# A change to a kernel

A Trainium2 kernel in raw Bass for eight cores. Each change is traced through the code before it is run; then its result is given, and at the end why.

## The inputs

From the reference program:

~~~python
D_MODEL = 1024
BATCH = 8
SEQ = 2048
DEPTH = 2
DEC_BATCH = 128
DEC_SEQ = 1
PAST_LEN = 16384
N_MIXERS = 2
N_RET_LAYERS = (DEPTH + 1) // 2
N_MLP_LAYERS = DEPTH // 2
RET_HEADS = 4
RET_DK = D_MODEL // RET_HEADS
RET_DV = 2 * RET_DK
RET_QKW = RET_HEADS * RET_DK
RET_VW = RET_HEADS * RET_DV
RET_CHUNK = 128
ROPE_BASE = 10000.0
MLP_WIDTH = 2 * D_MODEL
MLP_GROUPS = 8
MLP_GW = MLP_WIDTH // MLP_GROUPS
MLP_CHUNK = 128
ALPHA = (2 * DEPTH) ** 0.25
BETA = (8 * DEPTH) ** -0.25
LN_EPS = 1e-5
def setup_inputs(seed: int = 0) -> dict:
    key = jax.random.key(seed)
    ks = jax.random.split(key, 16)
    f32 = jnp.float32
    x_prompt = jax.random.normal(ks[0], (BATCH, SEQ, D_MODEL), f32)
    x_sample = jax.random.normal(ks[1], (DEC_BATCH, DEC_SEQ, D_MODEL), f32)
    state_ret = 0.05 * jax.random.normal(ks[2], (N_RET_LAYERS, DEC_BATCH, RET_HEADS, RET_DK, RET_DV), f32)
    ln_gain = 1.0 + 0.01 * jax.random.normal(ks[3], (DEPTH, D_MODEL), f32)
    ln_bias = 0.01 * jax.random.normal(ks[4], (DEPTH, D_MODEL), f32)
    ret_scale = jnp.concatenate([
        jnp.full((2 * RET_QKW,), D_MODEL ** -0.5, f32),
        jnp.full((RET_VW,), BETA * D_MODEL ** -0.5, f32),
        jnp.full((RET_VW,), D_MODEL ** -0.5, f32)])
    w_in_ret = jax.random.normal(ks[5], (N_RET_LAYERS, D_MODEL, 2 * RET_QKW + 2 * RET_VW), f32) * ret_scale
    gn_gain_ret = 1.0 + 0.01 * jax.random.normal(ks[6], (N_RET_LAYERS, RET_VW), f32)
    w_out_ret = BETA * RET_VW ** -0.5 * jax.random.normal(ks[7], (N_RET_LAYERS, RET_VW, D_MODEL), f32)
    mlp_scale = jnp.concatenate([
        jnp.full((MLP_WIDTH,), BETA * D_MODEL ** -0.5, f32),
        jnp.full((2 * MLP_WIDTH,), D_MODEL ** -0.5, f32)])
    w_in_mlp = jax.random.normal(ks[8], (N_MLP_LAYERS, D_MODEL, 3 * MLP_WIDTH), f32) * mlp_scale
    ln_gain_mlp = 1.0 + 0.01 * jax.random.normal(ks[9], (N_MLP_LAYERS, MLP_WIDTH), f32)
    ln_bias_mlp = 0.01 * jax.random.normal(ks[10], (N_MLP_LAYERS, MLP_WIDTH), f32)
    w_spatial = MLP_CHUNK ** -0.5 * jax.random.normal(ks[11], (N_MLP_LAYERS, MLP_GROUPS, MLP_CHUNK, MLP_CHUNK), f32)
    b_spatial = 1.0 + 0.01 * jax.random.normal(ks[12], (N_MLP_LAYERS, MLP_GROUPS, MLP_CHUNK), f32)
    w_out_mlp = BETA * MLP_WIDTH ** -0.5 * jax.random.normal(ks[13], (N_MLP_LAYERS, MLP_WIDTH, D_MODEL), f32)
    return {'x_prompt': x_prompt, 'x_sample': x_sample, 'state_ret': state_ret,
            'ln_gain': ln_gain, 'ln_bias': ln_bias,
            'w_in_ret': w_in_ret, 'gn_gain_ret': gn_gain_ret, 'w_out_ret': w_out_ret,
            'w_in_mlp': w_in_mlp, 'ln_gain_mlp': ln_gain_mlp, 'ln_bias_mlp': ln_bias_mlp,
            'w_spatial': w_spatial, 'b_spatial': b_spatial, 'w_out_mlp': w_out_mlp}
~~~

## The kernel

This version passes the check below. Parts that the changes do not touch are left out, as marked.

~~~python
import math
from contextlib import ExitStack
import numpy as np
import concourse.bass as bass
import concourse.mybir as mybir
from concourse.bass_utils import run_bass_kernel_spmd
F32 = mybir.dt.float32
BF16 = mybir.dt.bfloat16
AF = mybir.ActivationFunctionType
ALU = mybir.AluOpType
T = 2048
D = 1024
H = 4
TB = 512
NB = T // TB
NCH = TB // 128
NU = H * NB
NG = NU * NCH
NS = 16
# ... lines 20 to 23 left out
def _consts():
# ... lines 25 to 28 left out
    c['ident'] = np.eye(128, dtype=f32)
# ... lines 30 to 44 left out
    c['cs_s'] = np.ascontiguousarray(np.broadcast_to(np.cos(angs).astype(f32)[None, :], (NS, 128)))
    c['sn_s'] = np.ascontiguousarray(np.broadcast_to(np.sin(angs).astype(f32)[None, :], (NS, 128)))
# ... lines 47 to 50 left out
    c['dk16'] = (np.eye(NS, dtype=f32) / 16.0)
# ... lines 52 to 54 left out
CONST_SHAPES = {
    'ident': [128, 128], 'mask16': [128, 512], 'kdec16': [128, 4], 'crossb': [128, 512],
    'cosT': [128, T], 'sinT': [128, T], 'cs_s': [NS, 128], 'sn_s': [NS, 128], 'causal': [128, 128],
    'dmask': [128, NS * NS], 'dk16': [NS, NS],
}
IN_SHAPES = {
    'x': [T, D], 'xT': [NB, 128, 8, TB], 'xs': [NS, D], 'xsT': [128, 8, NS], 'st': [NS, H, 256, 512],
    'w1': [16, 128, 4096], 'w2': [16, 128, 4096],
    'ln_gain': [2, D], 'ln_bias': [2, D], 'gncol': [128, 16], 'glcol': [128, 16], 'blcol': [128, 16],
    'lgm': [1, 2048], 'lbm': [1, 2048], 'wsT': [128, 1024], 'bsp': [1, 1024], 'ws00': [1, 8], 'bs0': [1, 8],
# ... lines 65 to 68 left out
def build_program(gl, g1):
    nc = bass.Bass("TRN2", target_bir_lowering=False)
    di = {}
    for n, s in list(IN_SHAPES.items()) + list(CONST_SHAPES.items()):
        di[n] = nc.dram_tensor(n, s, F32, kind="ExternalInput").ap()
    do = {n: nc.dram_tensor(n, s, F32, kind="ExternalOutput").ap() for n, s in OUT_SHAPES.items()}
    gscr = nc.dram_tensor("gscr", [16, 128, 16, 128], BF16).ap()
    x1scr = nc.dram_tensor("x1scr", [16, 128, D], F32).ap()
    with ExitStack() as es:
# ... lines 78 to 82 left out
        XT = at("XT", at0, [128, NB, 8, TB], BF16)
        slab0 = at0 + 32768
        slab = [at(f"slab{i}", slab0 + i * 8192, [128, 4096], BF16) for i in range(6)]
        col = [slab[i][:].rearrange("p (i k n) -> p i k n", i=4, k=8) for i in range(6)]
        row8 = [v3(slab[i][:], 8) for i in range(6)]
        row4 = [v3(slab[i][:], 4) for i in range(6)]
        p0 = slab0 + 6 * 8192
        c0 = p0 + 28672
        identb = at("identb", c0, [128, 128], BF16)
# ... lines 92 to 125 left out
        on = [at(f"on{i}", a0 + 27136 + 2048 * i, [128, 512], F32) for i in range(2)]
# ... lines 127 to 131 left out
        csn = at("csn", b0, [NS, 256], F32)
        dk16 = at("dk16", b0 + 1024, [NS, 16], F32)
# ... lines 134 to 152 left out
        YT = at("YT", a0 + 43008, [128, 16, 1024], BF16)
# ... lines 154 to 163 left out
        wb8 = at("wb8", a0 + 94464, [NS, 16], F32)
# ... lines 165 to 170 left out
        cst_ld = sem("cst_ld")
        id_ld = sem("id_ld")
        xT_ld = [sem(f"xT_ld{b}") for b in range(NB)]
        q0_ld = [sem(f"q0_ld{i}") for i in range(4)]
        slab_ld = [sem(f"slab_ld{i}") for i in range(6)]
# ... lines 176 to 185 left out
        sc_ld = sem("sc_ld")
# ... lines 187 to 270 left out
        def slab_need(i):
            if i == 0:
                return None
            return slab_ld[i % 6], 16 * (i // 6 + (0 if i % 6 == 0 else 1))
        ugs = []
        for hf in range(2):
# ... lines 277 to 322 left out
        def tensor_program(pe):
# ... lines 324 to 334 left out
            def transposes(bk, src, n, np_, full):
                pv = v3(bankb[bk][:, 0:n * np_], n)
                for i in range(n):
                    ins = pe.transpose(pv[:, i, :], src[0:np_, i * 128:(i + 1) * 128], identb[:np_, :np_])
                ins.then_inc(full, 1)
            def proj(n, i):
# ... lines 341 to 343 left out
                if h == 0 and i == 0:
                    pe.wait_ge(xT_ld[b], 32 if b == 0 else 16)
                if b == 0 and h == 0 and i < 4:
                    pe.wait_ge(q0_ld[i], 16)
                elif b == 0 and i == 0:
                    need(slab_need(s))
                elif b == 0 and i == 4:
                    need(slab_need(s + 1))
                for k in range(8):
                    if i < 4:
                        ins = pe.matmul(pt, col[s % 6][:, i, k, :], XT[:, b, k, :], start=(k == 0), stop=(k == 7))
                    else:
                        ins = pe.matmul(pt, XT[:, b, k, (i - 4) * 128:(i - 3) * 128], row8[(s + 1) % 6][:, k, :],
                                        start=(k == 0), stop=(k == 7))
                ins.then_inc(pj_full, 1)
            def gate(g):
                h, b, c = g // 16, g // 4 % 4, g % 4
                pt = take(('sg', g), next_bank('ring', RING))
                if g % 16 == 0:
                    need(slab_need(3 * h + 2))
                for k in range(8):
                    ins = pe.matmul(pt, XT[:, b, k, c * 128:(c + 1) * 128], row8[(3 * h + 2) % 6][:, k, :], start=(k == 0), stop=(k == 7))
                ins.then_inc(sg_full, 1)
            def scores(g):
                m, c = divmod(g, 4)
                par, cs = m % 2, slice(c * 128, (c + 1) * 128)
                pt = take(('sc', g), X)
                if c == 0:
                    pe.wait_ge(rope_pool, 4 * m + 4)
                for dt in range(2):
# ... lines 374 to 379 stand in the diff
            def update(g):
                m, c = divmod(g, 4)
                p0, p1 = take(('pu', g), X), take(('pu', g), Y)
                pe.wait_ge(kd_act, g + 1)
                pe.wait_ge(vh_act, g + 1)
                pe.matmul(p0, kd[g % 2][:, 0:128], vh[m % 2][:, c, :], start=True, stop=True)
                pe.matmul(p1, kd[g % 2][:, 128:256], vh[m % 2][:, c, :], start=True, stop=True).then_inc(pu_full, 1)
            def ret_out(g):
                m, c = divmod(g, 4)
                pt = take(('po', g), PO)
                first = g % 16 == 0
                pe.wait_ge(sc_dve, g + 1)
                ins = pe.matmul(pt, scb[g % 2][:], vh[m % 2][:, c, :], start=True, stop=first)
                if not first:
                    pe.wait_ge(qs_pool, n_qs(g))
                    pe.wait_ge(sbf_act, n_sbf(g - 1))
                    for dt in range(2):
                        ins = pe.matmul(pt, qs[g % 2][:, dt, :], Sbf[(g - 1) % 2][:, dt, :], start=False, stop=(dt == 1))
                ins.then_inc(po_full, 1)
            def gated(g):
                take(('gT', g), Z)
                pe.wait_ge(gt_pool, g + 1)
                transposes(Z, gt[g % 2], 4, 128, gT_full)
            def sample_proj(i, w, src):
                pt = take(('sp', i), next_bank('ring', RING))
                for k in range(8):
                    ins = pe.matmul(pt[0:NS, :], XTs[:, k, :], w(k), start=(k == 0), stop=(k == 7))
# ... lines 407 to 437 left out
                pe.wait_ge(sgt_pool, h + 1)
                transposes(Z, gts[:, h * 512:(h + 1) * 512], 4, NS, strn_full)
            def out_proj(k, nh, banks):
                tc = k % 16
                pt = take(('o', k, nh), next_bank('ring', banks))
                if k < 16:
                    if nh == 0:
                        pe.wait_ge(gi_ld[k % 3], 16 * (k // 3 + 1))
                    src, cs, s = gTi[k % 3], slice(0, 128), 12
                else:
                    src, cs, s = YT, slice(tc % 8 * 128, tc % 8 * 128 + 128), 28 + 16 * (tc // 8)
                for t in range(16):
                    if k % 8 == 0 and nh == 0 and t % 4 == 0 and k != 8:
                        need(slab_need(s + t // 4))
                    if k >= 16 and k % 8 == 0 and nh == 0:
                        hf = k // 8 - 2
                        pe.wait_ge(yt_pool, ugq[(hf, t // 4, t % 4, 1)] + 1)
                    ins = pe.matmul(pt, src[:, t, cs], row4[(s + t // 4) % 6][:, t % 4, nh * 512:(nh + 1) * 512],
                                    start=(t == 0), stop=(t == 15))
                ins.then_inc(o_full, 1)
            def flush(tc):
                take(('fl', tc), Z)
                pe.wait_ge(xb_act, tc + 1)
                transposes(Z, xb[tc % 2], 8, 128, fl_full)
            def sample_out(i, src, s, banks):
                pt = take(('sy', i), next_bank('ring', banks))
                for t in range(16):
# ... lines 465 to 471 stand in the diff
                    if g >= 0:
                        scores(g)
                        gate(g)
                        update(g)
                    if n < NU:
                        proj(n, order(n)[2 * c])
                    else:
                        out_proj(c, 0, RING)
                    if g >= 0:
                        outer(g)
# ... lines 482 to 490 stand in the diff
                    if n == NU and c > 0:
                        flush(c - 1)
                    if n < NU:
                        proj(n, order(n)[2 * c + 1])
                    else:
                        out_proj(c, 1, RING)
                    if g > 0:
                        gated(g - 1)
            for tc in range(4, 16):
                if tc == 4:
                    read_out(NG - 1)
                if tc == 6:
                    sample_gated(3)
                if tc == 8:
                    pe.wait_ge(strn_dve, strn_no[('g', 3)] + 1)
                    for i in range(2):
                        sample_out(i, gTs, 12, RING + (PO,))
                if tc == 11:
                    take(('strn', 'x', 0), Z)
                    pe.wait_ge(sxb_act, 1)
                    transposes(Z, xsb, 8, NS, strn_full)
                if tc == 12:
                    pe.wait_ge(ones_pool, 1)
                    pe.wait_ge(set_dve, 1)
                    for i in range(2):
                        pt = take(('set', i), (X, Y)[i])
                        pe.matmul(pt, onesb[:], wsTb[:, i * 4:(i + 1) * 4, :].rearrange("p a b -> p (a b)"),
# ... lines 518 to 523 left out
            for hf in range(2):
                for s in range(4):
                    sl = 16 + 16 * hf + s
                    need(slab_need(sl))
                    for j in range(8):
# ... lines 529 to 534 left out
                        for k in range(8):
                            ins = pe.matmul(pt, XT[:, tc // 4, k, tc % 4 * 128:tc % 4 * 128 + 128], row8[sl % 6][:, k, :],
# ... lines 537 to 553 left out
                for u in ugs:
# ... lines 555 to 558 left out
                    for kind, sl, full in (('u', su, u_full), ('g', sgl, g_full)):
                        pt = take((kind,) + u, next_bank('ug', (0, 1, 2, 3)))
                        if t == 0 and bl == 0:
                            need(slab_need(sl))
                        for k in range(8):
                            if t < 4:
                                ins = pe.matmul(pt, col[sl % 6][:, t, k, :], XT[:, 2 * hf + bl, k, :], start=(k == 0), stop=(k == 7))
                            else:
                                ins = pe.matmul(pt[0:NS, :], XTs[:, k, :], col[sl % 6][:, :, k, :], start=(k == 0), stop=(k == 7))
                        ins.then_inc(full, 1)
                    if late is not None:
                        mix(late)
                    late = u if t < 4 else None
                    if t == 3 and bl == 1 and fg > 0 and hf == 1:
                        take(('strn', 'y', fg - 1), Z)
                        pe.wait_ge(yt_pool, ugq[(1, fg - 1, 4, 0)] + 1)
                        transposes(Z, ysb[:, (fg - 1) * 512:fg * 512], 4, NS, strn_full)
                if late is not None:
                    mix(late)
                for j in range(8):
                    k = 16 + 8 * hf + j
                    if hf == 1 and j == 1:
                        take(('strn', 'y', 3), Z)
                        pe.wait_ge(yt_pool, len(ugs))
                        transposes(Z, ysb[:, 1536:2048], 4, NS, strn_full)
                    if hf == 1 and j == 2:
                        pe.wait_ge(strn_dve, strn_no[('y', 3)] + 1)
                        for i in range(2, 4):
                            sample_out(i, yTs, 44, (0, 1, 2, 3))
# ... lines 588 to 596 stand in the diff
            def gate(g):
                act.wait_ge(sg_full, g + 1)
                if g >= 3:
                    act.wait_ge(gt_pool, g - 2)
                act.activation(sg[g % 3][:], bank[home[('sg', g)]], AF.Silu).then_inc(sg_act, 1)
            def state(g):
                if g % 16 == 15:
                    return
                act.wait_ge(s_dve, g + 1)
                if g >= 2:
                    act.wait_ge(po_full, g)
                act.activation(Sbf[g % 2][:], S32[g // 16][:], AF.Copy).then_inc(sbf_act, 1)
            def values(n, i):
                act.wait_ge(pj_full, n_pj(n, i))
                if n >= 2:
                    act.wait_ge(po_full, 4 * (n - 1))
                act.activation(vh[n % 2][:, i - 4, :], bank[home[('pj', n, i)]], AF.Copy).then_inc(vh_act, 1)
            def sample_state(w):
                h, u = divmod(w, NS)
                act.wait_ge(ss_dve, w + 1)
                act.dma_start(out=do['ss'][u, h].rearrange("(dt p) e -> p dt e", p=128), in_=stu[w % 4][:]).then_inc(st_st[w % 4], 16)
                if w >= 2:
                    act.wait_ge(spos_full, w - 1)
                act.activation(s1b[w % 2][:], stu[w % 4][:], AF.Copy).then_inc(s1_act, 1)
            def normal(g):
                act.wait_ge(rstd_pool, g + 1)
                if g >= 2:
                    act.wait_ge(gt_pool, g - 1)
                act.activation(on[g % 2][:], bank[PO], AF.Identity, scale=mvt[g % 4][:, 2:3], bias=mvt[g % 4][:, 3:4]).then_inc(on_act, 1)
            def sample_in(h):
                for k in range(3):
                    i = 3 * h + k
                    act.wait_ge(sp_full, i + 1)
                    src = bank[home[('sp', i)]][0:NS, :]
                    if k == 0:
                        if h > 0:
                            act.wait_ge(qkb_dve, h)
                        act.activation(sqk[:], src, AF.Copy).then_inc(sp_act, 1)
                    elif k == 1:
                        if h >= 2:
                            act.wait_ge(su_full, NS * (h - 1))
                        act.activation(vsb[h % 2][:], src, AF.Copy).then_inc(sp_act, 1)
                    else:
                        if h >= 2:
                            act.wait_ge(sgt_pool, h - 1)
                        act.activation(ssg[h % 2][:], src, AF.Silu).then_inc(sp_act, 1)
            def sample_normal(h):
                act.wait_ge(srstd_pool, h + 1)
                if h > 0:
                    act.wait_ge(sgt_pool, h)
                act.activation(son[:], bank[SPOS][0:NS, :], AF.Identity, scale=smvt[:, 2:3], bias=smvt[:, 3:4]).then_inc(son_act, 1)
            def x1_bf16(k):
                act.wait_ge(ln_dve, k + 1)
                if k >= 2:
                    act.wait_ge(fl_full, k - 1)
                act.activation(xb[k % 2][:], R[k % 4][:], AF.Copy).then_inc(xb_act, 1)
            def x1_T(tc):
                act.wait_ge(fl_full, tc + 1)
                b, c = divmod(tc, 4)
                act.activation(XT[:, b, :, c * 128:(c + 1) * 128], v3(bankb[Z], 8), AF.Copy).then_inc(fl_act, 1)
            for n in range(NU + 1):
                for c in range(NCH):
                    g = 4 * (n - 1) + c
                    ia, ib = order(min(n, NU - 1))[2 * c:2 * c + 2]
                    if g >= 0:
                        keys(g)
                        if g > 0:
                            normal(g - 1)
                        gate(g)
                        state(g)
                    if n % 4 == 1 and n > 4 and c == 1:
                        sample_normal(n // 4 - 1)
                    if n < NU and ia >= 4:
# ... lines 670 to 676 stand in the diff
                    if n == NU and c > 0:
                        x1_bf16(c - 1)
                        x1_T(c - 1)
            normal(NG - 1)
            for tc in range(4, 16):
                x1_bf16(tc - 1)
                if tc == 5:
                    sample_normal(3)
                if tc == 10:
                    act.wait_ge(sln_dve, 1)
                    act.activation(xsb[:], Rs[:], AF.Copy).then_inc(sxb_act, 1)
                x1_T(tc - 1)
            x1_bf16(15)
            for hf in range(2):
                for s in range(4):
                    for j in range(8):
                        if hf == 0 and s == 0 and j == 2:
                            x1_T(15)
                        i = 32 * hf + 8 * s + j
                        act.wait_ge(v_full, i + 1)
                        if 8 * s + j >= 3:
                            act.wait_ge(gv_dve, i - 2)
                        elif hf == 1:
                            act.wait_ge(yt_pool, 32)
                        act.activation(gelu[i % 3][:], bank[home[('v', hf, s, j)]], AF.Gelu).then_inc(gv_act, 1)
                    if hf == 1:
                        act.wait_ge(sp_full, 13 + s)
# ... lines 704 to 706 left out
                        act.activation(gvs[:, s * 512:(s + 1) * 512], bank[home[('sp', 12 + s)]][0:NS, :], AF.Gelu).then_inc(sp_act, 1)
                for u in ugs:
                    if u[0] != hf:
                        continue
                    q = ugq[u]
                    np_ = 128 if u[2] < 4 else NS
                    act.wait_ge(u_full, q + 1)
                    if u[1:] == (0, 0, 0):
                        act.wait_ge(gv_dve, 32 * (hf + 1))
                    if q >= 3:
                        act.wait_ge(yt_pool, q - 2)
                    act.activation(gelu[q % 3][:np_, :], bank[home[('u',) + u]][:np_, :], AF.Gelu).then_inc(gu_act, 1)
                    act.wait_ge(g_full, q + 1)
                    if q >= 2:
                        act.wait_ge(p_dve, q - 1)
                    act.activation(tanh[q % 2][:np_, :], bank[home[('g',) + u]][:np_, :], AF.Tanh, scale=0.5).then_inc(th_act, 1)
            for i in range(4):
                act.wait_ge(st_st[i], 16 * NG // 4)
        def vector_program(dve):
            seq = [0]
            def step(ins):
                ins.then_inc(dve_seq, 1)
                seq[0] += 1
                return seq[0]
            def stats(srcs, outs):
                for o, s in zip(outs, srcs):
                    last = step(dve.bn_stats(o, s))
# ... lines 734 to 739 stand in the diff
            def state(g):
                dve.wait_ge(pu_full, g + 1)
                h = g // 16
                s = S32[h][:].rearrange("p a b -> p (a b)")
                if g % 16 == 0:
                    if h == 3:
                        dve.wait_ge(sp_st, 16)
                    dve.tensor_copy(s, pair).then_inc(s_dve, 1)
                else:
                    dve.wait_ge(sbf_act, n_sbf(g - 1))
                    dve.scalar_tensor_tensor(s, s, gl[h], pair, ALU.mult, ALU.add).then_inc(s_dve, 1)
            def rope(n, i):
                p = bank[home[('pj', n, i)]]
                j = 2 * n + i // 2
                dve.wait_ge(pj_full, n_pj(n, i))
                if i == 0:
                    dve.wait_ge(cs_ld[n % 2], 32 * (n // 2 + 1))
                for kk, tab in ((0, cosb), (1, sinb)) if i % 2 == 0 else ((2, sinb), (3, cosb)):
                    x = 4 * j + kk
                    if x >= 6:
                        jo, ko = divmod(x - 6, 4)
                        dve.wait_ge(rope_pool, 2 * jo + (1 if ko in (0, 2) else 2))
                    ins = dve.tensor_tensor(ropet[x % 6][:], p, tab[n % 2][:], ALU.mult)
                ins.then_inc(rope_dve, 1)
            def ret_stats(g):
                dve.wait_ge(po_full, g + 1)
                if g >= 4:
# ... lines 767 to 782 left out
            cs2 = csn[:, 0:128].unsqueeze(1).to_broadcast([NS, 2, 128])
            sn2 = csn[:, 128:256].unsqueeze(1).to_broadcast([NS, 2, 128])
            def sample_rope(h):
                dve.wait_ge(sp_act, 3 * h + 1)
                dve.wait_ge(dve_seq, seq[0])
                if h == 0:
                    dve.wait_ge(sc_ld, 80)
# ... lines 790 to 834 left out
                last = step(dve.bn_stats(lstt[k % 4][:, nh, :], r))
                if nh == 1:
                    dve.wait_ge(dve_seq, last)
                    dve.bn_aggr(lmvt[k % 4][:, 0:2], lstt[k % 4][:]).then_inc(lmv_dve, 1)
            def layer_norm(r, mv, gain, bias, mv_ready, rstd_ready, done):
                dve.wait_ge(mv_ready[0], mv_ready[1])
                m = step(dve.scalar_tensor_tensor(r, r, mv[:, 0:1], gain, ALU.subtract, ALU.mult))
                dve.wait_ge(dve_seq, m)
                dve.wait_ge(rstd_ready[0], rstd_ready[1])
                dve.scalar_tensor_tensor(r, r, mv[:, 2:3], bias, ALU.mult, ALU.add).then_inc(done, 1)
            def normal(k):
                if k == 0:
                    dve.wait_ge(lnb_ld, 32)
                elif k == 16:
                    dve.wait_ge(lnb_ld, 64)
                layer_norm(R[k % 4][:], lmvt[k % 4][:], lnb[:, 0, :], lnb[:, 1, :], (lmv_dve, k + 1), (lrstd_pool, k + 1), ln_dve)
            def sample_residual(li):
                for nh in range(2):
                    i = 2 * li + nh
                    r = Rs[:, nh * 512:(nh + 1) * 512]
                    dve.wait_ge(sy_full, i + 1)
                    if li == 0:
                        dve.wait_ge(xs_ld, 16)
                    else:
                        dve.wait_ge(sxb_act, 1)
                    dve.scalar_tensor_tensor(r, r, ALPHA, bank[home[('sy', i)]][0:NS, :], ALU.mult, ALU.add).then_inc(sy_dve, 1)
                dve.wait_ge(sy_dve, 2 * li + 2)
                stats([Rs[:, 0:512], Rs[:, 512:1024]], [sstt[:, 0, :], sstt[:, 1, :]])
# ... lines 863 to 869 stand in the diff
                    ia, ib = order(min(n, NU - 1))[2 * c:2 * c + 2]
                    if g >= 0:
                        masked(g)
                        state(g)
                    if n == NU and c > 0:
                        normal(c - 1)
                    if g > 1:
                        gated(g - 2)
                    if n == NU:
                        residual(c, 0)
                    if g >= 0:
                        sample_state(g)
                        ret_stats(g)
                    if n % 4 == 1 and n > 4 and c == 0:
# ... lines 884 to 892 stand in the diff
                        rope(n, ib)
                    elif n == NU:
                        residual(c, 1)
            normal(3)
            gated(NG - 2)
            for tc in range(4, 16):
                if tc == 6:
                    sample_gated(3)
                if tc == 8:
                    sample_residual(0)
                if tc == 11:
                    dve.wait_ge(strn_full, strn_no[('x', 0)] + 1)
                    dve.tensor_copy(XTs[:], v3(bankb[Z][:, 0:8 * NS], 8)).then_inc(strn_dve, 1)
                    dve.wait_ge(set_ld, 48)
                    dve.wait_ge(po_full, NG)
                    dve.tensor_tensor(wsTb[:], wsTf[:], causal[:].unsqueeze(1).to_broadcast([128, 8, 128]), ALU.mult).then_inc(set_dve, 1)
                    m = step(dve.tensor_scalar(bsb[:], bsb[:], 0.5, None, ALU.mult))
                    m = step(dve.tensor_scalar(glcol[:], glcol[:], 0.5, None, ALU.mult))
                    m = step(dve.tensor_scalar(blcol[:], blcol[:], 0.5, None, ALU.mult))
                if tc == 13:
                    dve.wait_ge(dve_seq, m)
                    dve.wait_ge(sp_st, 16 * H)
                    for i in range(2):
                        dve.wait_ge(set_full, i + 1)
                        for gi in range(4 * i, 4 * i + 4):
                            for ft in (2 * gi, 2 * gi + 1):
                                dve.scalar_tensor_tensor(cbT[:, ft, :], bank[(X, Y)[i]][:, gi % 4 * 128:(gi % 4 + 1) * 128], blcol[:, ft:ft + 1],
                                                         bsb[:, gi, :], ALU.mult, ALU.add).then_inc(set_dve, 1)
# ... lines 921 to 926 left out
            for hf in range(2):
# ... lines 928 to 954 left out
                def finish(u):
# ... lines 956 to 968 left out
                    else:
                        if u[1] == 0:
                            dve.wait_ge(mv_st, 16)
                            g3 = gvs[:].rearrange("p (a b) -> p a b", a=8)
                            a = step(dve.tensor_tensor(g3, g3, wb8[:, 0:8].unsqueeze(2).to_broadcast([NS, 8, 256]), ALU.mult))
                            dve.wait_ge(dve_seq, a)
                            a = step(dve.tensor_tensor(g3, g3, wb8[:, 8:16].unsqueeze(2).to_broadcast([NS, 8, 256]), ALU.add))
# ... lines 976 to 998 left out
                for j in range(8):
                    k = 16 + 8 * hf + j
                    if hf == 1 and j == 1:
                        no = strn_no[('y', 3)]
                        dve.wait_ge(strn_full, no + 1)
                        dve.tensor_copy(yTs[:, 12:16, :], v3(bankb[Z][:, 0:4 * NS], 4)).then_inc(strn_dve, 1)
                    if hf == 1 and j == 2:
                        sample_residual(1)
                    for nh in range(2):
                        residual(k, nh)
                    normal(k)
        def gpsimd_program(pool):
            seq = [0]
            def step(ins):
                ins.then_inc(pool_seq, 1)
                seq[0] += 1
                pool.wait_ge(pool_seq, seq[0])
            def rstd(mv, np_, done, neg):
                step(pool.tensor_scalar(mv[:np_, 2:3], mv[:np_, 1:2], EPS, None, ALU.add))
                ins = pool.tensor_tensor(mv[:np_, 2:3], mv[:np_, 2:3], mhalf[:np_, :], ALU.pow)
                if neg:
                    step(ins)
                    ins = pool.tensor_scalar(mv[:np_, 3:4], mv[:np_, 0:1], mv[:np_, 2:3], -1.0, ALU.mult, ALU.mult)
                ins.then_inc(done, 1)
            def load_slab(i):
                if i >= 48:
                    return
                if i >= 6:
# ... lines 1027 to 1037 stand in the diff
                dst = (qT if i == 0 else kT)[par]
                pool.wait_ge(rope_dve, 4 * n + 2 * i + 2)
                if n >= 2:
                    pool.wait_ge(po_full, 4 * (n - 1))
                pool.tensor_tensor(dst[:, 0, :], ropet[x % 6][:], ropet[(x + 2) % 6][:], ALU.subtract).then_inc(rope_pool, 1)
                pool.tensor_tensor(dst[:, 1, :], ropet[(x + 3) % 6][:], ropet[(x + 1) % 6][:], ALU.add).then_inc(rope_pool, 1)
            def scaled(g):
                if g % 16 == 0:
                    return
                m, c = divmod(g, 4)
                h = g // 16
                pool.wait_ge(rope_pool, 4 * m + 2)
                if g >= 2:
                    pool.wait_ge(po_full, g - 1)
                pool.tensor_tensor(qs[g % 2][:], qT[m % 2][:, :, c * 128:(c + 1) * 128],
                                   cross[:, h, :].unsqueeze(1).to_broadcast([128, 2, 128]), ALU.mult).then_inc(qs_pool, 1)
            def sample_key(w):
                h, u = divmod(w, NS)
                pool.wait_ge(qkb_dve, h + 1)
                if w >= 2:
                    pool.wait_ge(su_full, w - 1)
                pool.tensor_scalar(kmb[w % 2][:], qkb[h % 2][:, 256:512], dk16[:, u:u + 1], 1.0, ALU.mult, ALU.mult).then_inc(km_pool, 1)
            def gated(g):
                pool.wait_ge(on_act, g + 1)
                pool.wait_ge(sg_act, g + 1)
                if g >= 2:
                    pool.wait_ge(gT_full, g - 1)
                pool.tensor_tensor(gt[g % 2][:], on[g % 2][:], sg[g % 3][:], ALU.mult).then_inc(gt_pool, 1)
            def sample_gated(h):
# ... lines 1067 to 1093 stand in the diff
                        load_slab(3 * (n // 4 + 1) + 1)
                    if c == 1 and n % 4 == 1 and n > 1:
                        load_slab(3 * (n // 4 + 1) + 2)
                    if n == NU and c > 0:
                        pool.wait_ge(lmv_dve, c)
                        rstd(lmvt[c - 1], 128, lrstd_pool, False)
                    if g > 0:
                        gated(g - 1)
                    if n < NU and c > 0 and order(n)[2 * c - 1] < 4:
                        rope(n, order(n)[2 * c - 1] // 2)
                    if 0 <= g + 1 < NG:
                        scaled(g + 1)
                        sample_key(g + 1)
                    if n % 4 == 1 and n > 4 and c == 2:
                        sample_gated(n // 4 - 1)
                    if g >= 0:
                        pool.wait_ge(mv_dve, g + 1)
                        rstd(mvt[g % 4], 128, rstd_pool, True)
                    if n % 4 == 1 and n > 4 and c == 0:
                        pool.wait_ge(smv_dve, n // 4)
                        rstd(smvt, NS, srstd_pool, True)
            pool.wait_ge(lmv_dve, 4)
            rstd(lmvt[3], 128, lrstd_pool, False)
            gated(NG - 1)
            load_slab(17)
            for tc in range(4, 16):
                if tc == 5:
                    pool.wait_ge(smv_dve, 4)
# ... lines 1122 to 1128 left out
            for hf in range(2):
                s0 = 16 + 16 * hf
                for i in range(2, 9):
                    load_slab(s0 + i)
# ... lines 1133 to 1135 left out
                load_slab(s0 + 9)
# ... lines 1137 to 1147 left out
                for u in ugs:
# ... lines 1149 to 1164 left out
                    if u[2] == (4 if hf else 3) and (hf or u[3] == 1):
                        load_slab(s0 + 10 + 2 * u[1])
                        load_slab(s0 + 11 + 2 * u[1])
# ... lines 1168 to 1174 left out
        def sync_program(sp):
            def load_cs(n):
# ... lines 1177 to 1179 left out
                sp.dma_start(out=cosb[n % 2][:], in_=di['cosT'][:, t0:t0 + TB]).then_inc(cs_ld[n % 2], 16)
                sp.dma_start(out=sinb[n % 2][:], in_=di['sinT'][:, t0:t0 + TB]).then_inc(cs_ld[n % 2], 16)
            def load_state(w):
                if w >= NG:
                    return
                if w >= 4:
                    sp.wait_ge(st_st[w % 4], 16 * (w // 4))
                    sp.wait_ge(s1_act, w - 3)
                h, u = divmod(w, NS)
                sp.dma_start(out=stu[w % 4][:], in_=di['st'][u, h].rearrange("(dt p) e -> p dt e", p=128)).then_inc(st_ld[w % 4], 16)
            def store_gated(g):
                h, tc = divmod(g, 16)
                sp.wait_ge(gT_dve, g + 1)
                sp.dma_start(out=gscr[tc][:, 4 * h:4 * h + 4, :], in_=gTo[g % 4][:]).then_inc(gst[g % 4], 16)
            def load_gated(tc):
                if tc >= 16:
                    return
                if tc >= 3:
                    sp.wait_ge(o_full, 2 * (tc - 3) + 2)
                sp.wait_ge(gst[tc % 4], 16 * ((48 + tc) // 4 + 1))
                sp.dma_start(out=gTi[tc % 3][:], in_=gscr[tc]).then_inc(gi_ld[tc % 3], 16)
            def load_R(k):
                src = di['x'][k * 128:(k + 1) * 128, :] if k < 16 else x1scr[k - 16]
                if k >= 4:
                    sp.wait_ge(r_st[k % 4], 16 * (k // 4))
                if 4 <= k < 20:
                    sp.wait_ge(xb_act, k - 3)
                sp.dma_start(out=R[k % 4][:], in_=src).then_inc(r_ld[k % 4], 16)
            def store_R(k):
                dst = x1scr[k] if k < 16 else do['y'][(k - 16) * 128:(k - 15) * 128, :]
                sp.wait_ge(ln_dve, k + 1)
                sp.dma_start(out=dst, in_=R[k % 4][:]).then_inc(r_st[k % 4], 16)
# ... lines 1212 to 1229 stand in the diff
            for n in range(1, NU + 1):
                for c in range(NCH):
                    g = 4 * (n - 1) + c
                    if n == NU and c == 0:
                        sp.wait_ge(po_full, 4 * (NU - 1))
                        sp.wait_ge(rope_dve, 4 * NU)
                        for k in range(4):
                            load_R(k)
                        sp.wait_ge(rope_pool, 4 * NU)
                        load_ln(0)
                    load_state(g + 3)
                    if g > 1:
                        store_gated(g - 2)
                    if g % 16 == 15:
                        sp.wait_ge(s_dve, g + 1)
                        sp.dma_start(out=do['sp'][g // 16].rearrange("(dt p) e -> p dt e", p=128), in_=S32[g // 16][:]).then_inc(sp_st, 16)
                    if c == 2 and n + 1 < NU:
                        load_cs(n + 1)
                    if n == NU - 1 and c == 0:
                        for tc in range(3):
                            load_gated(tc)
                    if n == NU and c > 0:
                        store_R(c - 1)
                        load_gated(c + 2)
            for tc in range(4, 16):
                load_R(tc)
                if tc == 4:
# ... lines 1257 to 1259 left out
                    sp.dma_start(out=wsTf[:], in_=v3(di['wsT'], 8)).then_inc(set_ld, 16)
                    sp.dma_start(out=bsb[:], in_=v3(di['bsp'][0, :].partition_broadcast(128), 8)).then_inc(set_ld, 16)
                    sp.wait_ge(gt_pool, NG)
                    sp.dma_start(out=causal[:], in_=di['causal']).then_inc(set_ld, 16)
                if tc == 7:
                    sp.wait_ge(sgt_pool, 4)
                    sp.dma_start(out=Rs[:], in_=di['xs']).then_inc(xs_ld, 16)
# ... lines 1267 to 1272 left out
            for hf in range(2):
                if hf == 1:
                    sp.wait_ge(r_st[0], 16 * 6)
                    sp.wait_ge(r_st[1], 16 * 6)
                    for i in range(2):
                        if i == 1:
                            sp.wait_ge(gvs_pool, 2)
                        sp.dma_start(out=lgb[:], in_=di['lgm'][0, i * 1024:(i + 1) * 1024].partition_broadcast(NS)).then_inc(lg_ld[i], 16)
                        sp.dma_start(out=lbb[:], in_=di['lbm'][0, i * 1024:(i + 1) * 1024].partition_broadcast(NS)).then_inc(lg_ld[i], 16)
# ... lines 1282 to 1335 left out
def kernel(x_prompt, x_sample, state_ret, ln_gain, ln_bias, w_in_ret, gn_gain_ret, w_out_ret,
# ... lines 1337 to 1346 left out
    shared = {
        'w1': _slabs_ret(A(w_in_ret)[0], A(w_out_ret)[0]), 'w2': _slabs_mlp(A(w_in_mlp)[0], A(w_out_mlp)[0]),
# ... lines 1349 to 1354 left out
        'ws00': A(A(w_spatial)[0][:, 0, 0].reshape(1, 8)), 'bs0': A(A(b_spatial)[0][:, 0].reshape(1, 8)),
# ... lines 1356 to 1358 left out
    for c in range(N_CORES):
        m = dict(shared)
        m['x'] = x_prompt[c]
        m['xT'] = A(x_prompt[c].reshape(NB, TB, 8, 128).transpose(0, 3, 2, 1))
# ... lines 1363 to 1375 left out
~~~

## The check

Each version is built for the chip and then run in the instruction-level simulator with its race detector on. The run must end, and the outputs must be finite and agree with the reference within bounds. A version can fail by a data race, a semaphore race, a deadlock, NaN or inf, wrong values, a read of memory that it has not written, or a refusal by the build. The simulator fills memory that was never written with NaN and refuses most reads of bytes that still belong to an earlier tile.

## Change 1, to the kernel above

~~~diff
--- before.py
+++ after.py
@@ -374,6 +374,8 @@
                     ins = pe.matmul(pt[:, 0:128], kT[par][:, dt, cs], qT[par][:, dt, cs], start=(dt == 0), stop=(dt == 1))
                 ins.then_inc(sc_full, 1)
                 take(('kT', g), Y)
+                if g == 0:
+                    pe.wait_ge(id_ld, 16)
                 for dt in range(2):
                     ins = pe.transpose(bankb[Y][:, dt * 128:(dt + 1) * 128], kT[par][:, dt, cs], identb[:])
                 ins.then_inc(kT_full, 1)
@@ -465,7 +467,6 @@
                     ins = pe.matmul(pt[0:NS, :], src[:, t, :], row4[(s + t // 4) % 6][:, t % 4, i % 2 * 512:(i % 2 + 1) * 512],
                                     start=(t == 0), stop=(t == 15))
                 ins.then_inc(sy_full, 1)
-            pe.wait_ge(id_ld, 16)
             for n in range(NU + 1):
                 for c in range(NCH):
                     g = 4 * (n - 1) + c
@@ -482,9 +483,9 @@
                         ret_out(g)
                         if g > 0:
                             read_out(g - 1)
-                    if n % 4 == 0 and n < NU and c == 2:
+                    if n % 4 == 0 and n < NU and c == (3 if n == 0 else 2):
                         sample_in(n // 4)
-                    if n % 4 == 0 and n < NU and c == 3:
+                    if (n % 4 == 0 and 0 < n < NU and c == 3) or (n == 1 and c == 0):
                         sample_q(n // 4)
                     if n % 4 == 1 and n > 4 and c == 3:
                         sample_gated(n // 4 - 1)
@@ -588,9 +589,10 @@
                     for nh in range(2):
                         out_proj(k, nh, (0, 1, 2, 3))
         def scalar_program(act):
-            act.wait_ge(cst_ld, 16 * 6)
             def keys(g):
                 act.wait_ge(kT_full, g + 1)
+                if g == 0:
+                    act.wait_ge(cst_ld, 16 * 6)
                 if g >= 2:
                     act.wait_ge(pu_full, g - 1)
                 act.activation(kd[g % 2][:], bankb[Y][:, 0:256], AF.Copy, scale=kdec[:, g // 16:g // 16 + 1]).then_inc(kd_act, 1)
@@ -670,7 +672,7 @@
                         values(n, ia)
                     if g >= 0:
                         sample_state(g)
-                    if n % 4 == 0 and n < NU and c == 2:
+                    if n % 4 == 0 and n < NU and c == (3 if n == 0 else 2):
                         sample_in(n // 4)
                     if n < NU and ib >= 4:
                         values(n, ib)
@@ -734,6 +736,8 @@
                 dve.wait_ge(dve_seq, last)
             def masked(g):
                 dve.wait_ge(sc_full, g + 1)
+                if g == 0:
+                    dve.wait_ge(cst_ld, 16 * 6)
                 if g >= 2:
                     dve.wait_ge(po_full, g - 1)
                 dve.tensor_tensor(scb[g % 2][:], bank[X][:, 0:128], mask[:, g // 16, :], ALU.mult).then_inc(sc_dve, 1)
@@ -863,7 +867,6 @@
                 no = 5 if li == 0 else 7
                 dve.bn_aggr(smvt[:, 0:2], sstt[:, 0:2, :]).then_inc(smv_dve, 1)
                 layer_norm(Rs[:], smvt[:], lnb[:NS, 0, :], lnb[:NS, 1, :], (smv_dve, no), (srstd_pool, no), sln_dve)
-            dve.wait_ge(cst_ld, 16 * 6)
             for n in range(NU + 1):
                 for c in range(NCH):
                     g = 4 * (n - 1) + c
@@ -884,9 +887,9 @@
                         sample_stats(n // 4 - 1)
                     if n % 4 == 1 and n > 4 and c == 3:
                         sample_gated(n // 4 - 1)
-                    if n % 4 == 0 and n < NU and c == 2:
+                    if n % 4 == 0 and n < NU and c == (3 if n == 0 else 2):
                         sample_rope(n // 4)
-                    if n % 4 == 0 and n < NU and c == 3:
+                    if (n % 4 == 0 and 0 < n < NU and c == 3) or (n == 1 and c == 0):
                         sample_q(n // 4)
                     if n < NU and ia < 4:
                         rope(n, ia)
@@ -1027,11 +1030,10 @@
                     s, n = slab_free(i - 6)
                     pool.wait_ge(s, n)
                 src = di['w1'][i] if i < 16 else di['w2'][(i - 16) % 16]
-                if i == 0:
-                    for t in range(4):
-                        pool.dma_start(out=slab[0][:, t * 1024:(t + 1) * 1024], in_=src[:, t * 1024:(t + 1) * 1024]).then_inc(q0_ld[t], 16)
-                else:
-                    pool.dma_start(out=slab[i % 6][:], in_=src).then_inc(slab_ld[i % 6], 16)
+                pool.dma_start(out=slab[i % 6][:], in_=src).then_inc(slab_ld[i % 6], 16)
+            def load_q0(t):
+                cols = slice(t * 1024, (t + 1) * 1024)
+                pool.dma_start(out=slab[0][:, cols], in_=di['w1'][0][:, cols]).then_inc(q0_ld[t], 16)
             def rope(n, i):
                 par, j = n % 2, 2 * n + i
                 x = 4 * j
@@ -1067,27 +1069,28 @@
                 pool.wait_ge(son_act, h + 1)
                 pool.wait_ge(sp_act, 3 * h + 3)
                 pool.tensor_tensor(gts[:, h * 512:(h + 1) * 512], son[:], ssg[h % 2][:], ALU.mult).then_inc(sgt_pool, 1)
+            load_q0(0)
             for hf in range(2):
                 pool.dma_start(out=XT[:, 0, 4 * hf:4 * hf + 4, :], in_=di['xT'][0][:, 4 * hf:4 * hf + 4, :]).then_inc(xT_ld[0], 16)
-                if hf == 0:
-                    load_slab(0)
-            pool.dma_start(out=identb[:], in_=di['ident']).then_inc(id_ld, 16)
+            for t in range(1, 4):
+                load_q0(t)
             load_slab(1)
             pool.dma_start(out=XTs[:], in_=di['xsT']).then_inc(xsT_ld, 16)
             load_slab(2)
-            pool.dma_start(out=XT[:, 1, :, :], in_=di['xT'][1]).then_inc(xT_ld[1], 16)
+            pool.dma_start(out=identb[:], in_=di['ident']).then_inc(id_ld, 16)
             pool.dma_start(out=dmk[:], in_=v3(di['dmask'], NS)).then_inc(dm_ld, 16)
-            for b in range(2, 4):
+            for b in range(1, 4):
                 pool.dma_start(out=XT[:, b, :, :], in_=di['xT'][b]).then_inc(xT_ld[b], 16)
             for i in range(3, 6):
                 load_slab(i)
             step(pool.memset(mhalf[:], -0.5))
             pool.memset(onesb[:], 1.0).then_inc(ones_pool, 1)
-            pool.wait_ge(cst_ld, 16 * 6)
-            pool.wait_ge(sc_ld, 80)
             for n in range(NU + 1):
                 for c in range(NCH):
                     g = 4 * (n - 1) + c
+                    if n == 0 and c == 3:
+                        pool.wait_ge(cst_ld, 16 * 6)
+                        pool.wait_ge(sc_ld, 80)
                     if c == 3 and n % 4 == 3:
                         load_slab(3 * (n // 4 + 2))
                     if c == 1 and n % 4 == 0 and n > 0:
@@ -1212,18 +1215,22 @@
             def load_ln(li):
                 for i, nm in enumerate(('ln_gain', 'ln_bias')):
                     sp.dma_start(out=lnb[:, i, :], in_=di[nm][li, :].partition_broadcast(128)).then_inc(lnb_ld, 16)
+            sp.wait_ge(q0_ld[0], 16)
             load_cs(0)
+            sp.dma_start(out=csn[:, 0:128], in_=di['cs_s']).then_inc(sc_ld, 16)
+            sp.dma_start(out=csn[:, 128:256], in_=di['sn_s']).then_inc(sc_ld, 16)
+            sp.dma_start(out=dk16[:], in_=di['dk16']).then_inc(sc_ld, 16)
+            sp.dma_start(out=wb8[:, 0:8], in_=di['ws00'][0, :].partition_broadcast(NS)).then_inc(sc_ld, 16)
+            sp.dma_start(out=wb8[:, 8:16], in_=di['bs0'][0, :].partition_broadcast(NS)).then_inc(sc_ld, 16)
+            sp.wait_ge(xT_ld[0], 32)
+            sp.wait_ge(q0_ld[3], 16)
             sp.dma_start(out=mask[:], in_=v3(di['mask16'], 4)).then_inc(cst_ld, 16)
             sp.dma_start(out=kdec[:], in_=di['kdec16']).then_inc(cst_ld, 16)
             sp.dma_start(out=cross[:], in_=v3(di['crossb'], 4)).then_inc(cst_ld, 16)
             sp.dma_start(out=gncol[:], in_=di['gncol']).then_inc(cst_ld, 16)
             sp.dma_start(out=glcol[:], in_=di['glcol']).then_inc(cst_ld, 16)
             sp.dma_start(out=blcol[:], in_=di['blcol']).then_inc(cst_ld, 16)
-            sp.dma_start(out=csn[:, 0:128], in_=di['cs_s']).then_inc(sc_ld, 16)
-            sp.dma_start(out=csn[:, 128:256], in_=di['sn_s']).then_inc(sc_ld, 16)
-            sp.dma_start(out=dk16[:], in_=di['dk16']).then_inc(sc_ld, 16)
-            sp.dma_start(out=wb8[:, 0:8], in_=di['ws00'][0, :].partition_broadcast(NS)).then_inc(sc_ld, 16)
-            sp.dma_start(out=wb8[:, 8:16], in_=di['bs0'][0, :].partition_broadcast(NS)).then_inc(sc_ld, 16)
+            sp.wait_ge(slab_ld[1], 16)
             load_cs(1)
             for w in range(3):
                 load_state(w)
~~~

### Trace

1. The hunks in order.
- PE `scores`: adds `pe.wait_ge(id_ld, 16)` at g == 0, after `take(('kT', g), Y)`. The same wait before the main loop goes.
- PE loop: `sample_in(0)` moves from (n=0, c=2) to (0, 3); `sample_q(0)` moves from (0, 3) to (1, 0). Ring banks, bank Z, `strn_full`.
- ACT: the `cst_ld` wait of 96 moves into `keys(0)`; `sample_in(0)` moves as on PE.
- DVE: the `cst_ld` wait moves into `masked(0)`; `sample_rope(0)` moves to (0, 3), `sample_q(0)` to (1, 0).
- Pool: `load_slab` loses its i == 0 branch; `load_q0(t)` loads quarters of `slab[0]` on `q0_ld[t]`. The initial DMAs are reordered. The `cst_ld`/`sc_ld` waits move to n=0, c=3.
- SP: the `sc_ld` group moves before the `cst_ld` group. New waits are on `q0_ld[0]`, `xT_ld[0]`, `q0_ld[3]` and `slab_ld[1]`.

2. Slab semaphore counts. `slab_need(i)` gives `16 * (i // 6 + (0 if i % 6 == 0 else 1))`, so slab 6 needs 16 on `slab_ld[0]` and slab 0 must add nothing there. Without its special branch `load_slab(0)` would add 16. Is it called? The new prologue calls `load_q0(0)`, `load_q0(1..3)`, `load_slab(1)`, `load_slab(2)` and `load_slab(3..5)`; the loop's first is `load_slab(6)`. Slab 0 therefore goes only through `q0_ld`, and slab 6 makes the first 16 on `slab_ld[0]`. The four slices 0:1024 to 3072:4096 cover the 4096 columns, and `proj` waits `q0_ld[i]` for i < 4. The DMAs cast F32 to BF16 from the Pool queue, which the Trainium skill assigns to software descriptor generation; that is legal, as before.

3. Can SP's new waits hang? They need `q0_ld[0]`, both halves of `xT_ld[0]` (32), `q0_ld[3]` and `slab_ld[1]`. Pool issues all of these before its loop with no wait on another engine, since `load_slab` waits only for i >= 6. No cycle starts here.

4. Can a wait be met by the wrong increments? `xT_ld[0]` gets two DMAs and is awaited at its total, 32. `cst_ld` has six DMAs and is awaited at 96; `sc_ld` has five and is awaited at 80. The Trainium skill warns that two DMAs in flight on one semaphore make a partial count meaningless, but totals are safe. `slab_ld[1]` at 16 is shared with slab 7, issued at n=4, c=1 behind `slab_free(1)`. SP issues `load_cs(1)` only after this wait, and DVE's `rope(1, 0)` needs `cs_ld[1]` at 32, so slab 7's increment comes after SP has passed. No ambiguity is left.

5. Removed constant waits, engine by engine.
- ACT: `kdec` is read in `keys`, first at g=0, after the new wait. - None of the other ACT operands printed is loaded on `cst_ld`.
- DVE: `mask` is first read in `masked(0)`, directly after the new wait. Before it, in n=0, DVE runs `rope` (own `cs_ld` wait) and `sample_rope(0)` (own `sc_ld` wait of 80 for `csn`). `glcol` and `blcol` are read at tc=11 and tc=13.
- Pool: before c=3 of n=0 only `rope` runs, on `ropet`. `cross` is read by `scaled`, and `scaled(0)` returns at once. `dk16` is read by `sample_key(0)`, called at g+1 = 0, which is n=0, c=3, after both waits in that iteration. `mhalf` is Pool's own memset.

6. Does Pool's wait at n=0, c=3 block something the constants need? The waits precede a possible `rope(0, ...)` at c=3. The `cst_ld` DMAs need only step 3's prologue loads. It closes.

7. `identb`. PE reads it in transposes. In n=0 there is now none: `sample_in` is matmuls, and `sample_q(0)` runs at (1, 0), after `scores(0)` in that iteration. The wait stands just before the kT transpose loop. Had `sample_q(0)` stayed at (0, 3) it would have read `identb` unguarded; the move covers it. The body of `sample_q` is left out, but its place in the order settles this.

8. `sample_in(0)` at (0, 3): does the ring deadlock? PE's order is proj(order[6]), sp0, sp1, sp2, proj(order[7]). Pool rotates pairs only at odd positions 1, 3 and 5 (`order(n)[2 * c - 1] < 4`, c = 1..3), while `scores` needs `rope_pool` 4, so positions 6 and 7 must be value projections. ACT runs values(ia), `sample_in(0)`, values(ib): the same order as PE. DVE's `sample_rope(0)` waits `sp_act` >= 1 and `sc_ld` 80; no rope of this trip stands behind it. Even if sp2 reuses the bank of proj(order[6]), ACT has freed it before its sp0 copy. Slab 2 and `XTs` waits of `sample_in` are in lines left out; the old place, (0, 2), already came ahead of `gate(0)`'s slab 2 wait, so nothing in the diff removes a wait from them.

9. Is the key chain still in time? Pool at (0, 3) runs `sample_key(0)`, which waits `qkb_dve` >= 1. DVE supplies this in the sample work of (0, 3), needing PE sp0, ACT and `sc_ld` at 80. DVE's `ropet` reuse waits in n=0 (x = 6, 7) want Pool rotations of the first pair, issued at an earlier c, before `sample_key(0)`. No cycle. `outer(0)` follows at (1, 0).

10. `sample_q(0)` at (1, 0) on PE and DVE. DVE's order is masked(0), state(0), sample_state(0), ret_stats(0), sample_q(0), rope(1, ia). PE's is scores(0), gate(0), update(0), proj(1, ia), outer(0), ret_out(0), sample_q(0), proj(1, ib). Could PE need rope(1, ia) before `sample_q`? That needs another ring take on proj(1, ia)'s bank between them. The trip n=4, c=3 has the same sequence of takes with g >= 0, but its ia is a value freed by ACT, so the likeness alone does not settle it. After proj(1, ia) the printed takes up to `sample_q` are PO in `ret_out` and whatever `outer` takes, whose lines are left out. At n=5, c=3 DVE similarly runs `sample_gated` ahead of its ropes, but there too ia is a value. A stall needs `outer` to wrap the whole ring within one trip. DVE's `sample_state(0)` already stands before rope(1, ia) and presumably waits for `outer(0)`'s result in both versions; a wrap there would stall regardless of the moved line. So `sample_q` adds no new dependency between `outer` and rope.

11. First use of the sample query. `read_out(g - 1)` runs only for g > 0, so `read_out(0)` is at (1, 1), after `sample_q(0)` on both engines. ACT's `sample_state(0)` waits `ss_dve`, not the query. On bank Z, `strn` for q0 remains the first tenant; the next, `gated(0)`, is PE at (1, 1), and DVE has run `sample_q(0)` by then. The transposes' order, hence `strn_no`, is unchanged: the next is `sample_q(1)` at n=4, c=3. The index `n // 4` is 0 at n=1, and the condition excludes n=0 at c=3, so each head is done once.

12. Reordered loads: XT[1] now follows `dmask`. `proj` waits `xT_ld[b]` at 16 for b = 1..3 and 32 for b = 0, unchanged. No buffer or address moves, so space is unchanged.

13. Weighing. No fault was found. The riskiest new access is the kT transpose's read of `identb` after the early wait was removed, closed by `pe.wait_ge(id_ld, 16)` at g == 0 with `sample_q(0)` moved behind it. The residual risk is in the unseen bodies of `sample_q`, `outer` and `take`. The forecast is that the version ends with the right values.

Verdict before the run: it passes the check (chance of passing: 91 in 100).

### Result

The version passed the check. It also gave the right result on a Trainium2 chip.

## Why change 1 passed

A near version failed with a semaphore race:

~~~text
SemaphoreRace: SP (I-14427) waits for semaphore $102 xT_ld0 >= 16, which can be met by Pool (I-12731) (incremented it to 16) and also by Pool (I-12732) (incremented it to 32): on hardware the wait may pass after either.
~~~

From that version to this one:

~~~diff
--- before.py
+++ after.py
@@ -1216,5 +1216,5 @@
                 for i, nm in enumerate(('ln_gain', 'ln_bias')):
                     sp.dma_start(out=lnb[:, i, :], in_=di[nm][li, :].partition_broadcast(128)).then_inc(lnb_ld, 16)
-            sp.wait_ge(xT_ld[0], 16)
+            sp.wait_ge(q0_ld[0], 16)
             load_cs(0)
             sp.dma_start(out=csn[:, 0:128], in_=di['cs_s']).then_inc(sc_ld, 16)
~~~

The easiest place to break is SP's new first wait. Pool loads `XT[:, 0, ...]` in two halves, and each DMA adds 16 to `xT_ld[0]`. Nothing orders the two completions, so a wait for 16 could pass after either half.

The near version had `sp.wait_ge(xT_ld[0], 16)` there. The message names that wait, met by Pool (I-12731) reaching 16 and also by Pool (I-12732) reaching 32. The rule comes from the message; the Trainium skill's DMA page agrees that two DMAs in flight on one semaphore make a partial count ambiguous.

This version waits `sp.wait_ge(q0_ld[0], 16)`. Only `load_q0(0)` increments `q0_ld[0]`, because each `q0_ld[t]` has one DMA and `load_slab` no longer has the branch that incremented `q0_ld`. The later `sp.wait_ge(xT_ld[0], 32)` and PE's `32 if b == 0 else 16` take the full total.

The rest holds by moved waits. `identb` is first read after `pe.wait_ge(id_ld, 16)` in `scores(0)`, with `sample_q(0)` moved behind it. `kdec` and `mask` follow the `cst_ld` wait of 96 in `keys(0)` and `masked(0)`. Pool waits for `cst_ld` and `sc_ld` before `sample_key(0)`.

The trace in hindsight. The forecast was right. Step 4 decided it: `xT_ld[0]` is awaited at its total of 32, and step 2 keeps `slab_ld[0]` free of an extra 16. Step 4 did not single out SP's first wait, `q0_ld[0]`, which has one increment; step 13 ranked `identb` as the riskiest place instead. Steps 8 to 11 rested partly on left-out lines: the bodies of `sample_q`, `sample_rope` and `outer`, the `order` function, and the word "presumably" in step 10. The pass settles for the simulator that the moved sample work neither hangs nor reads early, and the chip gave the right result in its own run.

To carry over. When a start-up wait is placed on a load split into several DMAs that share one semaphore, check that it asks for the full total or for a semaphore with a single increment, or that each increment it does not count is ordered after the wait or after the increments it counts.
